# A change to a kernel

A Trainium2 kernel in Tile. Each change is traced through the code before it is run; then its result is given, and at the end why.

## The inputs

From the reference program:

~~~python
D_MODEL = 1024
BATCH = 1
SEQ = 1024
DEPTH = 1
N_ATT_HEADS = 4
ATT_DK = 64
ATT_DV = 2 * ATT_DK
ATT_QK_W = N_ATT_HEADS * 2 * ATT_DK
ATT_V_W = N_ATT_HEADS * ATT_DV
Q_BLOCK = 128
CHUNK = 128
SGU_GROUPS = 4
SGU_GROUP_DIM = 128
SGU_W = SGU_GROUPS * SGU_GROUP_DIM
IN_W = 2 * ATT_QK_W + ATT_V_W + 2 * SGU_W
BRANCH_W = ATT_V_W + SGU_W
N_EXPERTS = 16
CAP_FACTOR = 2
D_FF_EXPERT = 2048
EPS = 1e-6
kernel_name = "hybrid_diffattn_sgu_ec_moe_encoder"
_drawn_inputs = setup_inputs
def setup_inputs(seed: int = 0) -> dict:
    key = jax.random.key(seed)
    ks = jax.random.split(key, 24)
    f32 = jnp.float32
    L, D = DEPTH, D_MODEL
    nrm = lambda k, shape, scale: jax.random.normal(k, shape, f32) * scale
    return {
        "x": jax.random.normal(ks[0], (BATCH, SEQ, D), f32),
        "norm_mix_g": 1.0 + nrm(ks[1], (L, D), 0.02),
        "w_in": nrm(ks[2], (L, D, IN_W), D ** -0.5),
        "w_gate": nrm(ks[3], (L, D, 2 * D), D ** -0.5),
        "b_gate": nrm(ks[4], (L, 2 * D), 0.02),
        "lam_q1": nrm(ks[5], (L, ATT_DK), 0.1),
        "lam_k1": nrm(ks[6], (L, ATT_DK), 0.1),
        "lam_q2": nrm(ks[7], (L, ATT_DK), 0.1),
        "lam_k2": nrm(ks[8], (L, ATT_DK), 0.1),
        "subln_g": 1.0 + nrm(ks[9], (L, ATT_DV), 0.02),
        "sgu_ln_g": 1.0 + nrm(ks[10], (L, SGU_W), 0.02),
        "sgu_ln_b": nrm(ks[11], (L, SGU_W), 0.02),
        "sgu_w": nrm(ks[12], (L, SGU_GROUPS, CHUNK, CHUNK), CHUNK ** -0.5),
        "sgu_b": 1.0 + nrm(ks[13], (L, SGU_GROUPS, CHUNK), 0.02),
        "w_branch": nrm(ks[14], (L, BRANCH_W, D), (BRANCH_W // 2) ** -0.5),
        "w_out": nrm(ks[15], (L, D, D), D ** -0.5),
        "norm_ffn_g": 1.0 + nrm(ks[16], (L, D), 0.02),
        "w_router": nrm(ks[17], (L, D, N_EXPERTS), D ** -0.5),
        "w_e_gate": nrm(ks[18], (L, N_EXPERTS, D, D_FF_EXPERT), D ** -0.5),
        "w_e_up": nrm(ks[19], (L, N_EXPERTS, D, D_FF_EXPERT), D ** -0.5),
        "w_e_down": nrm(ks[20], (L, N_EXPERTS, D_FF_EXPERT, D), D_FF_EXPERT ** -0.5),
        "final_norm_g": 1.0 + nrm(ks[21], (D,), 0.02),
    }
def setup_inputs(seed=0):
    import zlib
    import numpy as np
    out = dict(_drawn_inputs(seed))
    spreads = {}
    factors = {'b_gate': 8.0,
     'lam_q1': 8.0,
     'lam_k2': 3.091,
     'subln_g': 5.011,
     'sgu_ln_g': 6.726,
     'sgu_ln_b': 7.367,
     'sgu_b': 7.644,
     'norm_ffn_g': 4.49,
     'final_norm_g': 2.749}
    for name, (base, spread) in spreads.items():
        noise = np.random.default_rng([zlib.crc32(name.encode()), seed]).standard_normal(out[name].shape)
        drawn = base * np.exp(spread * noise) if base else spread * noise
        out[name] = __import__('jax').numpy.asarray(drawn.astype(out[name].dtype))
    for name, factor in factors.items():
        out[name] = (out[name] * factor).astype(out[name].dtype)
    return out
~~~

## The kernel

This version passes the check below. Lines that stand in the diff are not repeated here, as marked.

~~~python
import math
from contextlib import ExitStack
import concourse.bass as bass
import concourse.tile as tile
from concourse import mybir
from concourse._compat import with_exitstack
F32 = mybir.dt.float32
F32R = mybir.dt.float32r
BF = mybir.dt.bfloat16
I32 = mybir.dt.int32
AF = mybir.ActivationFunctionType
OP = mybir.AluOpType
AX = mybir.AxisListType
S, D = 1024, 1024
H = 4
# ... lines 16 to 22 stand in the diff
    return ap.bitcast(F32)
@with_exitstack
def block_kernel(ctx, tc, x, wpre, wexp, cols, rows, sguw, out):
    nc = tc.nc
    ctx.enter_context(tc.manual_schedule())
# ... lines 28 to 57 stand in the diff
            state["load"] += 1
        while state["split"] <= min(i + sa, NPIECE - 1):
            split(state["split"])
            state["split"] += 1
    def take(i):
        return hi.pop(i), lo.pop(i)
    colt = cst.tile([128, 33 + 128], F32, name="colt")
    nc.gpsimd.dma_start(colt, cols)
    g_mix, b_gate, g_sub, g_ffn = colt[:, 0:8], colt[:, 8:24], colt[:, 24:25], colt[:, 25:33]
    w_r = colt[:, 33:161].rearrange("p (k e) -> p k e", k=8)
    ramp = cst.tile([128, 128], F32, name="ramp")
    nc.gpsimd.iota(ramp, pattern=[[1, 128]], base=0, channel_multiplier=-1,
                   allow_small_or_imprecise_dtypes=True)
    ident = cst.tile([128, 128], F32, name="ident")
    nc.vector.tensor_scalar(ident, ramp, 0.0, None, op0=OP.is_equal)
    tri = cst.tile([128, 128], BF, name="tri")
    nc.vector.tensor_scalar(tri, ramp, 0.0, None, op0=OP.is_ge)
    ones_b = cst.tile([128, 128], BF, name="ones_b")
    nc.vector.memset(ones_b, 1.0)
    ones_f = cst.tile([128, 128], F32, name="ones_f")
    nc.vector.memset(ones_f, 1.0)
    slots_f = cst.tile([128, 128], F32, name="slots_f")
    nc.gpsimd.iota(slots_f, pattern=[[1, 128]], base=1, channel_multiplier=0,
                   allow_small_or_imprecise_dtypes=True)
    stat = cst.tile([128, 8, 8], F32, name="stat")
    acc_d = drm.tile([S, D], F32, name="acc_d")
    h2_d = drm.tile([S, D], F32, name="h2_d")
    gate_d = drm.tile([16, 128, 1024], F32, name="gate_d")
    stk_d = drm.tile([10, 128, 1024], F32R, name="stk_d")
    def bcast_row(t, lo_, n):
        nc.gpsimd.dma_start(t, bass.AP(tensor=rows.tensor, offset=rows.offset + lo_, ap=[[0, 128], [1, n]]))
    def rstd_of(dst, ssq, n, eng=None):
        nc.vector.tensor_scalar(dst, ssq, 1.0 / n, EPS, op0=OP.mult, op1=OP.add)
        nc.vector.reciprocal(dst, dst)
        nc.scalar.activation(dst, dst, AF.Sqrt)
    xt = []
    for t in range(8):
        v = slot([128, 1024], F32, "x")
        nc.sync.dma_start(v, x[t * 128:(t + 1) * 128, :])
# ... lines 97 to 116 stand in the diff
                nc.tensor.transpose(p[:, j * 128:(j + 1) * 128], xt[4 * n + j][:, k * 128:(k + 1) * 128], ident)
            h_, l_ = hT[k][0][:, n * 512:(n + 1) * 512], hT[k][1][:, n * 512:(n + 1) * 512]
            nc.scalar.activation(h_, p, AF.Copy, scale=g_mix[:, k:k + 1])
            nc.vector.scalar_tensor_tensor(l_, p, g_mix[:, k:k + 1], f32(h_), op0=OP.mult, op1=OP.subtract)
    def gemm_t(p, w, rh, halves=(0, 1), cut=lambda w, k: w[:, k * 128:(k + 1) * 128], nk=8):
        wh, wl = w
        for ns in (halves if isinstance(halves[0], tuple) else (halves,)):
            for k in range(nk):
                rhh, rhl = rh[k]
                for a, b, first, last in ((wh, rhh, k == 0, False), (wh, rhl, False, False),
                                          (wl, rhh, False, k == nk - 1)):
                    for n in ns:
                        mm(p[:, n * 512:(n + 1) * 512], cut(a, k), b[:, n * 512:(n + 1) * 512],
                           start=first, stop=last)
    def gemm_n(p, lhs, ws):
        for k in range(8):
            lh, ll = lhs(k)
            wh, wl = ws[k // 2]
            wh, wl = wh[:, (k % 2) * 512:(k % 2 + 1) * 512], wl[:, (k % 2) * 512:(k % 2 + 1) * 512]
# ... lines 136 to 155 stand in the diff
        p = pbig("psn")
        v = slot([128, 2, 512], F32, "sn")
        for j in range(2):
            t = 2 * tp + j
            gemm_n(p[:, j * 512:(j + 1) * 512], col_tok(t), ws)
            nc.scalar.activation(v[:, j], p[:, j * 512:(j + 1) * 512], AF.Gelu, accum_out=stat[:, 2, t:t + 1])
            nc.vector.tensor_scalar(stat[:, 3, t:t + 1], stat[:, 2, t:t + 1], -1.0 / 512, None, op0=OP.mult)
            nc.vector.tensor_scalar(v[:, j], v[:, j], stat[:, 3, t:t + 1], None, op0=OP.add)
            jk = slot([128, 512], F32, "junk")
            nc.scalar.activation(jk, v[:, j], AF.Square, accum_out=stat[:, 4, t:t + 1])
        sn.append(v)
    ws = None
    rstd_of(stat[:, 5, :], stat[:, 4, :], 512)
    for t in range(8):
        v = sn[t // 2][:, t % 2]
        nc.vector.scalar_tensor_tensor(v, v, stat[:, 5, t:t + 1], lng[:, 0], op0=OP.mult, op1=OP.mult)
        nc.vector.tensor_add(v, v, lng[:, 1])
    lam = cst.tile([128, 4], F32, name="lam")
    lj = cst.tile([128, 64], F32, name="lj")
    for j in range(2):
        o = 512 + 128 * j
        nc.vector.scalar_tensor_tensor(lj, sgub[:, o:o + 64], 1.0, sgub[:, o + 64:o + 128], op0=OP.mult,
                                       op1=OP.mult, accum_out=lam[:, j:j + 1])
    def gate_block(b):
        advance(PG + b, SA, RA)
        p = pbig("pg")
        gemm_t(p, take(PG + b), hT)
        g = slot([128, 1024], F32, "gst")
        nc.scalar.activation(g, p, AF.Sigmoid, bias=b_gate[:, b:b + 1])
        nc.gpsimd.dma_start(gate_d[b], g)
    for b in range(2):
        gate_block(b)
    bT = uT
    for g in range(4):
        p = pbig("pz")
        for c in range(8):
            mm(p[:, c * 128:(c + 1) * 128], sn[c // 2][:, c % 2, g * 128:(g + 1) * 128], swt[:, g, :],
               start=True, stop=True)
        z = slot([128, 8, 128], F32, "z")
        nc.vector.tensor_tensor(z, p.rearrange("p (c t) -> p c t", c=8),
                                sgub[:, None, g * 128:(g + 1) * 128].to_broadcast([128, 8, 128]), op=OP.add)
        nc.vector.tensor_mul(uT[g], uT[g], z.rearrange("p c t -> p (c t)"))
    for b in range(2, 16):
        gate_block(b)
# ... lines 200 to 206 stand in the diff
        p = pbig("pv")
        for j in range(2):
            gemm_n(p[:, j * 512:(j + 1) * 512], col_tok(2 * tp + j), ws)
        vh, vl = slot([128, 2, 512], F32R, "vh"), slot([128, 2, 512], F32R, "vl")
        pr = p.rearrange("p (a c) -> p a c", a=2)
        nc.scalar.activation(vh, pr, AF.Copy)
        nc.vector.tensor_sub(vl, pr, f32(vh))
        vv.append((vh, vl))
    ws = None
    stk = {}
    for h in range(H):
        Q = [slot([128, 1024], F32R, f"Q{c}") for c in range(2)]
        K = [slot([128, 1024], F32R, f"K{c}") for c in range(2)]
        LQ = slot([128, 1024], F32R, "LQ")
        LK = slot([128, 1024], F32R, "LK")
        for j, (dst, lw, sc) in enumerate(((Q, LQ, 0.125), (K, LK, 1.0))):
            advance(PQK + 2 * h + j, SA, RA)
            p = pbig("pqk")
            gemm_t(p, take(PQK + 2 * h + j), hT)
            for c in range(2):
                r, o = slice(64 * c, 64 * c + 64), slice(64 - 64 * c, 128 - 64 * c)
                nc.scalar.activation(dst[c][r], p[r], AF.Copy, scale=sc)
                nc.vector.scalar_tensor_tensor(lw[r], p[r], sc, f32(dst[c][r]), op0=OP.mult, op1=OP.subtract)
                nc.gpsimd.dma_start(dst[c][o], dst[c][r] if j == 0 else lw[r])
        st = [Q[0], Q[1], K[0], K[1], LQ]
        if h >= 2:
            for j in range(5):
                nc.gpsimd.dma_start(stk_d[(h - 2) * 5 + j], st[j])
# ... lines 235 to 255 stand in the diff
            r = slice(64 * c, 64 * c + 64)
            qs = slice(qt * 128, qt * 128 + 128)
            for n in range(2):
# ... lines 259 to 321 stand in the diff
        nc.scalar.activation(bh, bT[g], AF.Copy)
        nc.vector.tensor_sub(bl, bT[g], f32(bh))
        bhl.append((bh, bl))
    bT = uT = None
# ... lines 326 to 342 stand in the diff
    def gate_in(b):
        g = slot([128, 1024], F32, "gin")
        nc.sync.dma_start(g, gate_d[b])
        return g
    mx = []
    for dt in range(8):
        if dt % 2 == 0:
            advance(PBS + dt // 2, SA, RA)
            w = take(PBS + dt // 2)
        m = gate_in(8 + dt)
        p = pbig("pys")
        gemm_t(p, w, bhl, nk=4, cut=lambda w, k, o=(dt % 2) * 512: w[:, o + k * 128:o + (k + 1) * 128])
        nc.vector.tensor_mul(m, m, p)
        mx.append(m)
        if dt % 2 == 0:
            subln(dt // 2)
    oT = bhl = None
    mT = []
    for dt in range(8):
        if dt % 2 == 0:
            advance(PBA + dt // 2, SA, RA)
            w = take(PBA + dt // 2)
        ga = gate_in(dt)
        p = pbig("pya")
        gemm_t(p, w, ahl, nk=4, cut=lambda w, k, o=(dt % 2) * 512: w[:, o + k * 128:o + (k + 1) * 128])
        nc.vector.tensor_mul(ga, ga, p)
        nc.vector.tensor_add(ga, ga, mx[dt])
        mx[dt] = None
        mh, ml = slot([128, 1024], F32R, "mh"), slot([128, 1024], F32R, "ml")
        nc.scalar.activation(mh, ga, AF.Copy)
        nc.vector.tensor_sub(ml, ga, f32(mh))
        mT.append((mh, ml))
    ahl = None
    gfb = slot([128, 1024], F32, "gfb")
# ... lines 377 to 384 stand in the diff
    def sorted_list(src):
        dst = sml.tile([16, 128], F32, name="srt", bufs=2)
        cur = src
        for r in range(16):
            nc.vector.max(dst[:, 8 * r:8 * r + 8], cur)
            if r < 15:
                nx = sml.tile([16, 128], F32, name="srw", bufs=2)
                nc.vector.match_replace(nx, dst[:, 8 * r:8 * r + 8], cur, -3.0e38)
                cur = nx
        return dst
    def bitonic(m):
        d = 64
        while d:
            nx = sml.tile([16, 128], F32, name="bit", bufs=3)
            a = m.rearrange("p (b two d) -> p b two d", two=2, d=d)
            b = nx.rearrange("p (b two d) -> p b two d", two=2, d=d)
            nc.vector.tensor_tensor(b[:, :, 0], a[:, :, 0], a[:, :, 1], op=OP.max)
            nc.vector.tensor_tensor(b[:, :, 1], a[:, :, 0], a[:, :, 1], op=OP.min)
# ... lines 403 to 409 stand in the diff
        ts = slice(t * 128, t * 128 + 128)
        for k in range(8):
            (mh, ml), (wh, wl) = mT[k], wo[k]
            for a, b, f, l in ((mh, wh, k == 0, False), (mh, wl, False, False), (ml, wh, False, k == 7)):
                for n in range(2):
# ... lines 415 to 432 stand in the diff
        nc.vector.tensor_reduce(rs[:, 2:3], pl, axis=AX.X, op=OP.max)
        nc.vector.scalar_tensor_tensor(rs[:, 3:4], rs[:, 2:3], -1.0, rs[:, 1:2], op0=OP.mult, op1=OP.mult)
# ... lines 435 to 440 stand in the diff
        row = sml.tile([16, 128], F32, name="row", bufs=2)
        nc.vector.tensor_scalar(row, pt, sg, None, op0=OP.mult)
        srt = sorted_list(row)
        if t == 0:
            topv = srt
        else:
            m = sml.tile([16, 128], F32, name="bit", bufs=3)
            nc.vector.scalar_tensor_tensor(m, srt, -1.0, topv, op0=OP.mult, op1=OP.max)
            if t < 7:
# ... lines 450 to 456 stand in the diff
    nc.vector.tensor_copy(thb, pth)
    thbb = thb[:, None, :].to_broadcast([128, 8, 16])
    gt = cst.tile([128, 8, 16], BF, name="gt")
    eq = cst.tile([128, 8, 16], BF, name="eq")
    nc.vector.tensor_tensor(eq, aff, thbb, op=OP.is_equal)
    nc.vector.tensor_tensor(gt, aff, thbb, op=OP.is_gt)
    def prefix(p, m, last):
        mm(p, tri, m, start=True, stop=False)
        for t in range(1, 8):
            mm(p[:, t:, :], ones_b, m[:, t - 1:t, :].to_broadcast([128, 8 - t, 16]), start=False,
               stop=last and t == 7)
    pc = psml("pc", (128, 8, 16))
    prefix(pc, eq, False)
    for t in range(8):
        mm(pc, ones_b, gt[:, t:t + 1, :].to_broadcast([128, 8, 16]), start=False, stop=(t == 7))
    sel = cst.tile([128, 8, 16], BF, name="sel")
    nc.vector.scalar_tensor_tensor(sel, pc, float(CAP), eq, op0=OP.is_le, op1=OP.mult)
    nc.vector.tensor_add(sel, sel, gt)
    pc2 = psml("pc2", (128, 8, 16))
    prefix(pc2, sel, True)
    slotm = cst.tile([128, 8, 16], F32, name="slotm")
    nc.vector.tensor_tensor(slotm, pc2, sel, op=OP.mult)
    aux = cst.tile([128, 8, 16, 5], BF, name="aux")
    tmp = cst.tile([128, 8, 16], F32, name="auxt")
    nc.gpsimd.iota(aux[:, :, :, 0], pattern=[[1, 8], [0, 16]], base=0, channel_multiplier=0,
                   allow_small_or_imprecise_dtypes=True)
    nc.gpsimd.iota(aux[:, :, :, 1], pattern=[[0, 8], [0, 16]], base=0, channel_multiplier=1,
                   allow_small_or_imprecise_dtypes=True)
    nc.vector.tensor_copy(aux[:, :, :, 2], aff)
    nc.vector.tensor_tensor(tmp, aff, aux[:, :, :, 2], op=OP.subtract)
    nc.vector.tensor_copy(aux[:, :, :, 3], tmp)
    nc.vector.tensor_tensor(aux[:, :, :, 4], tmp, aux[:, :, :, 3], op=OP.subtract)
    IDX, GV, XS, XT, HT, GU = {}, {}, {}, {}, {}, {}
    def prep(e):
        oh = slot([128, 8, 128], BF, "oh")
        nc.vector.tensor_tensor(oh, slots_f[:, None, :].to_broadcast([128, 8, 128]),
                                slotm[:, :, e:e + 1].to_broadcast([128, 8, 128]), op=OP.is_equal)
        pa = psml("pa", (128, 8))
        for t in range(8):
            mm(pa[:, 0:5], oh[:, t, :], aux[:, t, e, :], start=(t == 0), stop=(t == 7))
        ax = sml.tile([128, 8], F32, name="ax", bufs=3)
        nc.vector.tensor_copy(ax[:, 0:5], pa[:, 0:5])
        idx = sml.tile([128, 1], I32, name="idx", bufs=3)
        nc.vector.scalar_tensor_tensor(idx, ax[:, 0:1], 128.0, ax[:, 1:2], op0=OP.mult, op1=OP.add)
        nc.vector.tensor_add(ax[:, 5:6], ax[:, 2:3], ax[:, 3:4])
        nc.vector.tensor_add(ax[:, 6:7], ax[:, 5:6], ax[:, 4:5])
        xs = slot([128, 1024], F32, "xs")
        nc.gpsimd.indirect_dma_start(out=xs, out_offset=None, in_=h2_d[:, :],
                                     in_offset=bass.IndirectOffsetOnAxis(ap=idx[:, :1], axis=0))
        IDX[e], GV[e], XS[e] = idx, ax[:, 6:7], xs
    def xst(e):
        xh, xl = slot([128, 8, 128], F32R, "xh"), slot([128, 8, 128], F32R, "xl")
        for j in range(2):
            pt = psml("pxs", (128, 4, 128))
            for k in range(4):
                nc.tensor.transpose(pt[:, k, :], XS[e][:, (4 * j + k) * 128:(4 * j + k + 1) * 128], ident)
            js = slice(4 * j, 4 * j + 4)
            nc.scalar.activation(xh[:, js], pt, AF.Copy)
            nc.vector.tensor_sub(xl[:, js], pt, f32(xh[:, js]))
# ... lines 516 to 526 stand in the diff
                for n in range(2):
                    mm(p[:, n * 512:(n + 1) * 512], a[:, k, :], b[:, n * 512:(n + 1) * 512], start=f, stop=l)
        hh = slot([128, 2, 512], F32, "hh")
        nc.scalar.activation(hh[:, 0], p[:, 0:512], AF.Silu)
# ... lines 531 to 544 stand in the diff
        base = NPRE + (e * 4 + q) * 12 + 8
        for f in range(4):
            advance(base + f, MSA, MRA)
            wh, wl = take(base + f)
            st, en = q == 0 and f == 0, q == 3 and f == 3
            for a, b, s_, l in ((0, wh, st, False), (0, wl, False, False), (1, wh, False, en)):
                for n in range(2):
                    mm(p[:, n * 512:(n + 1) * 512], ht[:, a, f, :], b[:, n * 512:(n + 1) * 512],
                       start=s_, stop=l)
        if q == 3:
            y = slot([128, 1024], F32, "y")
            nc.scalar.activation(y, p, AF.Copy, scale=GV[e])
            nc.gpsimd.indirect_dma_start(out=acc_d[:, :], out_offset=bass.IndirectOffsetOnAxis(
# ... lines 558 to 575 stand in the diff
    for t in range(8):
        ts = slice(t * 128, t * 128 + 128)
        v = slot([128, 1024], F32, "fx")
        nc.sync.dma_start(v, acc_d[ts, :])
        j = slot([128, 1024], F32, "fj")
        rs = sml.tile([128, 8], F32, name="rs", bufs=3)
        nc.scalar.activation(j, v, AF.Square, accum_out=rs[:, 0:1])
# ... lines 583 to 588 stand in the diff
    w_in, w_gate, w_br, w_out = a["w_in"][0], a["w_gate"][0], a["w_branch"][0], a["w_out"][0]
    def cols(w):
        return [b.reshape(8, 128, 128).transpose(1, 0, 2).reshape(128, 1024)
                for b in np.split(w, w.shape[1] // 128, axis=1)]
    def wide(w):
        return [w[256 * j:256 * j + 256].reshape(2, 128, 512).transpose(1, 0, 2).reshape(128, 1024)
                for j in range(4)]
    def branch(w):
        v = w.reshape(4, 128, 4, 2, 128).transpose(2, 1, 3, 0, 4)
        return [v[j].reshape(128, 1024) for j in range(4)]
    q, k, v, u, s = (w_in[:, 512 * j:512 * j + 512] for j in range(5))
    qk = [m for pair in zip(cols(q), cols(k)) for m in pair]
    pre = cols(u) + wide(s) + cols(w_gate) + wide(v) + qk + branch(w_br[512:]) + branch(w_br[:512]) \
        + [w_out[128 * j:128 * j + 128] for j in range(8)]
    wpre = np.stack(pre)
    ex = np.empty((E, 4, 12, 128, 1024), w_out.dtype)
    gate, up, down = a["w_e_gate"][0], a["w_e_up"][0], a["w_e_down"][0]
    ex[:, :, :8, :, :512] = gate.reshape(E, 8, 128, 4, 512).transpose(0, 3, 1, 2, 4)
    ex[:, :, :8, :, 512:] = up.reshape(E, 8, 128, 4, 512).transpose(0, 3, 1, 2, 4)
    ex[:, :, 8:] = down.reshape(E, 4, 4, 128, 1024)
    colv = np.concatenate([a["norm_mix_g"][0].reshape(8, 128).T, a["b_gate"][0].reshape(16, 128).T,
                           a["subln_g"][0].reshape(1, 128).T, a["norm_ffn_g"][0].reshape(8, 128).T,
                           a["w_router"][0].reshape(8, 128, 16).transpose(1, 0, 2).reshape(128, 128)], axis=1)
    rowv = np.concatenate([a["sgu_ln_g"][0], a["sgu_ln_b"][0], a["sgu_b"][0].reshape(-1),
                           a["lam_q1"][0], a["lam_k1"][0], a["lam_q2"][0], a["lam_k2"][0],
                           a["norm_ffn_g"][0], a["final_norm_g"]])
    sguw = a["sgu_w"][0].transpose(2, 0, 1)
    return [("x", a["x"][0]), ("wpre", wpre), ("wexp", ex.reshape(E * 48, 128, 1024)), ("cols", colv),
            ("rows", rowv), ("sguw", sguw)]
def kernel(**inputs):
    import numpy as _np
    import concourse.bacc as _bacc
    from concourse.bass_utils import run_bass_kernel_spmd as _run
    nc = _bacc.Bacc("TRN2", target_bir_lowering=False, num_devices=1)
    arrays, args = {}, []
    for name, a in _pack(inputs):
        a = _np.ascontiguousarray(a)
        arrays[name] = a
        args.append(nc.dram_tensor(name, a.shape, mybir.dt.from_np(a.dtype), kind="ExternalInput").ap())
    args.append(nc.dram_tensor("out_0", (S, D), F32, kind="ExternalOutput").ap())
    with tile.TileContext(nc) as tc:
        block_kernel(tc, *args)
    r = _run(nc, [arrays], core_ids=[0])
    return r.results[0]["out_0"].reshape(1, S, D)
~~~

## The check

Each version is built for the chip and then run in the instruction-level simulator with its race detector on. The run must end, and the outputs must be finite and agree with the reference within bounds. A version can fail by a data race, a semaphore race, a deadlock, NaN or inf, wrong values, a read of memory that it has not written, or a refusal by the build. The simulator fills memory that was never written with NaN and refuses most reads of bytes that still belong to an earlier tile. Tile gives a tile its slot at its first write; tiles of one tag take their slots in the order in which the code first writes them, while other ready work may be reordered; a deadlock over slots is found when the kernel is built. The race detector takes semaphore waits and drains, with what follows from them, as order. Queue order serves between TensorE's matmuls and transposes, except in the row-tile case below; on another engine it does not order a compute instruction's write after an earlier compute instruction's read, whatever the distance. It also counts as data races, when nothing orders them, two engines on one PSUM bank and 32-partition quadrant, reads included; two matmuls from different row tiles of one tiling mode into one bank and quadrant; and two Pool instructions in which different Q7 cores both read or both write the same 16 partitions, the cores being counted from each operand's start partition. A wait on an engine's compute instruction covers its earlier compute instructions. Most reads of SBUF or PSUM bytes last written under another tensor's name are refused, padding included.

## Change 1, to the kernel above

~~~diff
--- before.py
+++ after.py
@@ -16,7 +16,8 @@
 E, CAP = 16, 128
 EPS = 1e-6
 LAMBDA_INIT = 0.2
-NSLOT = 46
+NSLOT = 37
+NEXTRA = 10
 PU, PS_, PG, PV, PQK, PBS, PBA, PO = 0, 4, 8, 24, 28, 36, 40, 44
 NPRE = 52
 def f32(ap):
@@ -28,30 +29,39 @@
     cst = ctx.enter_context(tc.tile_pool(name="cst", bufs=1))
     big = ctx.enter_context(tc.tile_pool(name="big", bufs=1))
     sml = ctx.enter_context(tc.tile_pool(name="sml", bufs=2))
+    ext = ExitStack()
+    extra = {"pool": ext.enter_context(tc.tile_pool(name="ext0", bufs=1))}
     psp = ctx.enter_context(tc.tile_pool(name="psp", bufs=1, space=bass.MemoryType.PSUM))
     drm = ctx.enter_context(tc.tile_pool(name="drm", bufs=1, space=bass.MemoryType.DRAM))
     def slot(shape, dt, name):
         return big.tile(shape, dt, name=name, tag="s", bufs=NSLOT)
+    def slot2(shape, dt, name):
+        return extra["pool"].tile(shape, dt, name=name, tag="s2", bufs=NEXTRA)
     def pbig(name, shape=(128, 1024)):
         return psp.tile(list(shape), F32, name=name, tag="P", bufs=3)
     def psml(name, shape=(128, 512)):
         return psp.tile(list(shape), F32, name=name, tag="t", bufs=2)
     mm = nc.tensor.matmul
     raw, hi, lo = {}, {}, {}
-    state = {"load": 0, "split": 0}
+    state = {"load": 0, "split": 0, "live2": 0}
+    where = {0: False, 1: False}
     NPIECE = NPRE + E * 48
     def load(i):
-        t = slot([128, 1024], F32, "raw")
+        in2 = i >= NPRE and state["live2"] < NEXTRA
+        state["live2"] += in2
+        where[i] = in2
+        t = (slot2 if in2 else slot)([128, 1024], F32, "raw")
         src = wpre[i] if i < NPRE else wexp[i - NPRE]
         nc.sync.dma_start(t, src)
         raw[i] = t
     def split(i):
-        h = slot([128, 1024], F32R, "whi")
+        h = (slot2 if PO <= i < NPRE else slot)([128, 1024], F32R, "whi")
         l = slot([128, 1024], F32R, "wlo")
         r = raw.pop(i)
         nc.scalar.activation(h, r, AF.Copy)
         nc.vector.tensor_sub(l, r, f32(h))
         hi[i], lo[i] = h, l
+        state["live2"] -= where.pop(i)
     def advance(i, sa, ra):
         while state["load"] <= min(i + ra, NPIECE - 1):
             load(state["load"])
@@ -97,20 +107,17 @@
         xt.append(v)
         if t == 3:
             load(0)
-            state["load"] = 1
-    lng = slot([128, 2, 512], F32, "lng")
-    bcast_row(lng, 0, 1024)
-    sgub = slot([128, 768], F32, "sgub")
-    bcast_row(sgub, 1024, 768)
-    swt = slot([128, 4, 128], F32, "swt")
-    nc.gpsimd.dma_start(swt, sguw)
-    hT = [(slot([128, 1024], F32R, "hTh"), slot([128, 1024], F32R, "hTl")) for _ in range(8)]
-    def prep_half(n):
+            load(1)
+            state["load"] = 2
+    hT = [((slot2 if k < 5 else slot)([128, 1024], F32R, "hTh"), (slot2 if k < 5 else slot)([128, 1024], F32R, "hTl"))
+          for k in range(8)]
+    def norm_x(n):
         for t in range(4 * n, 4 * n + 4):
             j = slot([128, 1024], F32, "junk")
             nc.scalar.activation(j, xt[t], AF.Square, accum_out=stat[:, 0, t:t + 1])
             rstd_of(stat[:, 1, t:t + 1], stat[:, 0, t:t + 1], D)
             nc.vector.tensor_scalar(xt[t], xt[t], stat[:, 1, t:t + 1], None, op0=OP.mult)
+    def turn_x(n):
         for k in range(8):
             p = psml("pT") if k % 2 else pbig("pTb", (128, 512))
             for j in range(4):
@@ -136,20 +143,38 @@
             mm(p, lh, wh, start=(k == 0), stop=False)
             mm(p, lh, wl, start=False, stop=False)
             mm(p, ll, wh, start=False, stop=(k == 7))
-    SA, RA = 1, 3
-    prep_half(0)
-    prep_half(1)
+    SA, RA = 2, 5
+    norm_x(0)
+    turn_x(0)
+    advance(PU, 1, 1)
+    w0, w1 = take(PU), take(PU + 1)
+    pu0, pu1 = pbig("pu"), pbig("pu")
+    gemm_t(pu0, w0, hT, halves=(0,))
+    norm_x(1)
+    gemm_t(pu1, w1, hT, halves=(0,))
+    turn_x(1)
+    lng = slot([128, 2, 512], F32, "lng")
+    bcast_row(lng, 0, 1024)
+    sgub = slot([128, 768], F32, "sgub")
+    bcast_row(sgub, 1024, 768)
+    swt = slot([128, 4, 128], F32, "swt")
+    nc.gpsimd.dma_start(swt, sguw)
     uT = []
     for b in range(4):
-        advance(PU + b, SA, RA)
-        p = pbig("pu")
-        gemm_t(p, take(PU + b), hT, halves=((0,), (1,)) if b < 1 else (0, 1))
+        if b < 2:
+            p = (pu0, pu1)[b]
+            gemm_t(p, (w0, w1)[b], hT, halves=(1,))
+        else:
+            advance(PU + b, SA, RA)
+            p = pbig("pu")
+            gemm_t(p, take(PU + b), hT)
         u = slot([128, 1024], F32, "uT")
         nc.scalar.activation(u, p, AF.Gelu)
         uT.append(u)
+    xt = w0 = w1 = None
     def col_tok(t):
         return lambda k: (hT[k][0][:, t * 128:(t + 1) * 128], hT[k][1][:, t * 128:(t + 1) * 128])
-    advance(PS_, 3, 4)
+    advance(PS_, 4, 6)
     ws = [take(PS_ + j) for j in range(4)]
     sn = []
     for tp in range(4):
@@ -200,7 +225,7 @@
     nc.scalar.activation(lam[:, 0:2], lam[:, 0:2], AF.Exp)
     nc.vector.tensor_sub(lam[:, 2:3], lam[:, 1:2], lam[:, 0:1])
     nc.vector.tensor_scalar(lam[:, 2:3], lam[:, 2:3], -LAMBDA_INIT, None, op0=OP.add)
-    advance(PV, 3, 4)
+    advance(PV, 4, 6)
     ws = [take(PV + j) for j in range(4)]
     vv = []
     for tp in range(4):
@@ -235,21 +260,20 @@
         else:
             stk[h] = st
     hT = None
+    ext.close()
+    att = ExitStack()
+    attp = att.enter_context(tc.tile_pool(name="attp", bufs=1))
     oT = []
     steps = [(h, qt) for h in range(H) for qt in range(8)]
-    SC, PR, AA, AT, BIAS, ZZ = {}, {}, {}, {}, {}, {}
-    tabi = cst.tile([128, 1920], F32, name="tabi")
-    nc.gpsimd.iota(tabi, pattern=[[1, 1920]], base=-896, channel_multiplier=-1,
+    PR, AA, AT, ZZ = {}, {}, {}, {}
+    tabs = attp.tile([128, 1920], F32, name="tabs")
+    nc.gpsimd.iota(tabs, pattern=[[1, 1920]], base=-896, channel_multiplier=-1,
                    allow_small_or_imprecise_dtypes=True)
-    nc.scalar.activation(tabi, tabi, AF.Abs)
-    tabs = tabi
-    def st1(i):
+    nc.scalar.activation(tabs, tabs, AF.Abs)
+    ssq = cst.tile([128, 32], F32, name="ssq")
+    def scores(i):
         h, qt = steps[i]
-        if qt == 0:
-            nc.scalar.activation(tabs, tabs, AF.Copy, scale=0.25 if h else -0.25)
         Q0, Q1, K0, K1, LQ = stk[h]
-        zz = sml.tile([128, 8], F32, name="zz", bufs=4)
-        ZZ[i] = zz
         PR[i] = []
         for c, (Qc, Kc) in enumerate(((Q0, K0), (Q1, K1))):
             p = pbig("pS")
@@ -259,63 +283,107 @@
                 ns = slice(n * 512, n * 512 + 512)
                 mm(p[:, ns], Qc[:, qs], Kc[:, ns], start=True, stop=False)
                 mm(p[:, ns], LQ[r, qs], Kc[r, ns], start=False, stop=True)
-            s = slot([128, 1024], F32, "sc")
-            nc.vector.tensor_tensor_reduce(s, p, tabs[:, 896 - qt * 128:1920 - qt * 128], 1.0, -3.0e38,
-                                           op0=OP.add, op1=OP.max, accum_out=zz[:, c:c + 1])
-            nc.vector.tensor_scalar(zz[:, 2 + c:3 + c], zz[:, c:c + 1], -1.0, None, op0=OP.mult)
-            nc.scalar.activation(s, s, AF.Exp, bias=zz[:, 2 + c:3 + c], accum_out=zz[:, 4 + c:5 + c])
-            PR[i].append(s)
-    def st2(i):
-        zz = ZZ.pop(i)
-        p0, p1 = PR.pop(i)
+            PR[i].append(p)
+    def biasmax(i, c):
+        h, qt = steps[i]
+        if c == 0:
+            if qt == 0:
+                nc.scalar.activation(tabs, tabs, AF.Copy, scale=0.25 if h else -0.25)
+            ZZ[i] = sml.tile([128, 8], F32, name="zz", bufs=4)
+        zz = ZZ[i]
+        s = slot([128, 1024], F32, "sc")
+        nc.vector.tensor_tensor_reduce(s, PR[i][c], tabs[:, 896 - qt * 128:1920 - qt * 128], 1.0, -3.0e38,
+                                       op0=OP.add, op1=OP.max, accum_out=zz[:, c:c + 1])
+        nc.vector.tensor_scalar(zz[:, 2 + c:3 + c], zz[:, c:c + 1], -1.0, None, op0=OP.mult)
+        PR[i][c] = s
+    def expo(i, c):
+        zz, s = ZZ[i], PR[i][c]
+        nc.scalar.activation(s, s, AF.Exp, bias=zz[:, 2 + c:3 + c], accum_out=zz[:, 4 + c:5 + c])
+    def recips(i):
+        zz = ZZ[i]
         nc.vector.reciprocal(zz[:, 6:8], zz[:, 4:6])
         nc.vector.tensor_scalar(zz[:, 7:8], zz[:, 7:8], lam[:, 2:3], None, op0=OP.mult)
-        nc.scalar.activation(p0, p0, AF.Copy, scale=zz[:, 6:7])
-        nc.vector.scalar_tensor_tensor(p0, p1, zz[:, 7:8], p0, op0=OP.mult, op1=OP.add)
+        nc.scalar.activation(PR[i][0], PR[i][0], AF.Copy, scale=zz[:, 6:7])
+    def combine(i):
+        p0, p1 = PR.pop(i)
+        nc.vector.scalar_tensor_tensor(p0, p1, ZZ.pop(i)[:, 7:8], p0, op0=OP.mult, op1=OP.add)
         AA[i] = p0
-    def st3(i):
+    def turn(i):
+        a = AA[i]
+        p = pbig("pA", (128, 8, 128))
+        for k in range(8):
+            nc.tensor.transpose(p[:, k, :], a[:, k * 128:(k + 1) * 128], ident)
+        AA[i] = p
+    def a_hi(i):
+        qt = steps[i][1]
+        if qt % 4 == 0:
+            AT[0] = attp.tile([128, 8, 512], F32R, name="aTh", bufs=1)
+            AT[1] = attp.tile([128, 8, 512], F32R, name="aTl", bufs=1)
+        q4 = (qt % 4) * 128
+        nc.scalar.activation(AT[0][:, :, q4:q4 + 128], AA[i], AF.Copy)
+    def a_lo(i):
+        q4 = (steps[i][1] % 4) * 128
+        nc.vector.tensor_sub(AT[1][:, :, q4:q4 + 128], AA.pop(i), f32(AT[0][:, :, q4:q4 + 128]))
+    def av(i):
         h, qt = steps[i]
-        a = AA.pop(i)
-        if qt % 4 == 0:
-            AT[0] = [slot([128, 2, 512], F32R, "aTh") for _ in range(4)]
-            AT[1] = [slot([128, 2, 512], F32R, "aTl") for _ in range(4)]
-        q4 = (qt % 4) * 128
+        if qt % 4 != 3:
+            return
+        if qt == 3:
+            oT.append(slot([128, 1024], F32, "oT"))
+        p = psml("pO")
+        hs = slice(h * 128, h * 128 + 128)
+        for k in range(8):
+            vh, vl = vv[k // 2][0][:, k % 2, hs], vv[k // 2][1][:, k % 2, hs]
+            ah, al = AT[0][:, k, :], AT[1][:, k, :]
+            mm(p, vh, ah, start=(k == 0), stop=False)
+            mm(p, vl, ah, start=False, stop=False)
+            mm(p, vh, al, start=False, stop=(k == 7))
+        o = oT[h][:, (qt // 4) * 512:(qt // 4) * 512 + 512]
+        nc.scalar.activation(o, p, AF.Copy)
+        sq = slot([128, 512], F32, "sq")
+        nc.scalar.activation(sq, p, AF.Square)
+        p2 = psml("pq", (128, 4))
         for j in range(4):
-            p = psml("pA")
-            for kk in range(2):
-                k = 2 * j + kk
-                nc.tensor.transpose(p[:, kk * 128:(kk + 1) * 128], a[:, k * 128:(k + 1) * 128], ident)
-            pr = p[:, 0:256].rearrange("p (a q) -> p a q", a=2)
-            th, tl = AT[0][j][:, :, q4:q4 + 128], AT[1][j][:, :, q4:q4 + 128]
-            nc.scalar.activation(th, pr, AF.Copy)
-            nc.vector.tensor_sub(tl, pr, f32(th))
-        if qt % 4 == 3:
-            if qt == 3:
-                oT.append(slot([128, 1024], F32, "oT"))
-            p = psml("pO")
-            hs = slice(h * 128, h * 128 + 128)
-            for k in range(8):
-                vh, vl = vv[k // 2][0][:, k % 2, hs], vv[k // 2][1][:, k % 2, hs]
-                ah, al = AT[0][k // 2][:, k % 2, :], AT[1][k // 2][:, k % 2, :]
-                mm(p, vh, ah, start=(k == 0), stop=False)
-                mm(p, vh, al, start=False, stop=False)
-                mm(p, vl, ah, start=False, stop=(k == 7))
-            nc.scalar.activation(oT[h][:, (qt // 4) * 512:(qt // 4) * 512 + 512], p, AF.Copy)
-            if qt == 7:
-                stk.pop(h)
-                if h < 2:
-                    stk[h + 2] = [slot([128, 1024], F32R, f"ST{j}") for j in range(5)]
-                    for j in range(5):
-                        nc.gpsimd.dma_start(stk[h + 2][j], stk_d[h * 5 + j])
+            mm(p2[:, j:j + 1], sq[:, j * 128:(j + 1) * 128], ones_f[:, 0:1], start=True, stop=True)
+        nc.vector.tensor_copy(ssq[:, h * 8 + (qt // 4) * 4:h * 8 + (qt // 4) * 4 + 4], p2)
+        if qt == 7:
+            stk.pop(h)
+            if h < 2:
+                stk[h + 2] = [slot([128, 1024], F32R, f"ST{j}") for j in range(5)]
+                for j in range(5):
+                    nc.gpsimd.dma_start(stk[h + 2][j], stk_d[h * 5 + j])
     n = len(steps)
-    for i in range(-1, n + 1):
+    scores(0)
+    biasmax(0, 0)
+    expo(0, 0)
+    biasmax(0, 1)
+    expo(0, 1)
+    for i in range(n + 1):
+        if i > 0:
+            av_i = i - 2
+        if i < n:
+            recips(i)
         if i + 1 < n:
-            st1(i + 1)
-        if 0 <= i < n:
-            st2(i)
-        if 0 <= i - 1 < n:
-            st3(i - 1)
+            scores(i + 1)
+        if i > 0:
+            turn(i - 1)
+        if i + 1 < n:
+            biasmax(i + 1, 0)
+            expo(i + 1, 0)
+            biasmax(i + 1, 1)
+        if i > 0:
+            a_hi(i - 1)
+        if i + 1 < n:
+            expo(i + 1, 1)
+        if i < n:
+            combine(i)
+        if i > 0:
+            a_lo(i - 1)
+            av(i - 1)
     vv = None
+    att.close()
+    moe = ExitStack()
+    extra["pool"] = moe.enter_context(tc.tile_pool(name="ext1", bufs=1))
     bhl = []
     for g in range(4):
         bh, bl = slot([128, 1024], F32R, "bh"), slot([128, 1024], F32R, "bl")
@@ -326,17 +394,15 @@
     g_sub8 = cst.tile([128, 1], F32, name="g_sub8")
     nc.vector.tensor_scalar(g_sub8, g_sub, 1.0 - LAMBDA_INIT, None, op0=OP.mult)
     ahl = []
+    rstd_of(ssq, ssq, 128)
     def subln(h):
         ah, al = slot([128, 1024], F32R, "ah"), slot([128, 1024], F32R, "al")
         sq = slot([128, 1024], F32, "sq")
-        nc.scalar.activation(sq, oT[h], AF.Square)
         p = pbig("pss")
-        for n in range(2):
-            mm(p[:, n * 512:(n + 1) * 512], ones_f, sq[:, n * 512:(n + 1) * 512], start=True, stop=True)
-        nc.vector.tensor_scalar(sq, p, 1.0 / 128, EPS, op0=OP.mult, op1=OP.add)
-        nc.vector.reciprocal(sq, sq)
-        nc.scalar.activation(sq, sq, AF.Sqrt)
-        nc.vector.scalar_tensor_tensor(sq, oT[h], g_sub8, sq, op0=OP.mult, op1=OP.mult)
+        for j in range(8):
+            nc.tensor.transpose(p[:, j * 128:(j + 1) * 128], ssq[:, h * 8 + j:h * 8 + j + 1].to_broadcast([128, 128]),
+                                ident)
+        nc.vector.scalar_tensor_tensor(sq, oT[h], g_sub8, p, op0=OP.mult, op1=OP.mult)
         nc.scalar.activation(ah, sq, AF.Copy)
         nc.vector.tensor_sub(al, sq, f32(ah))
         ahl.append((ah, al))
@@ -377,8 +443,14 @@
     bcast_row(gfb, 1792, 1024)
     wr = cst.tile([128, 8, 16], F32, name="wr")
     nc.vector.tensor_tensor(wr, w_r, g_ffn[:, :, None].to_broadcast([128, 8, 16]), op=OP.mult)
-    advance(PO, 7, 8)
+    advance(PO, 7, 7)
     wo = [take(PO + k) for k in range(8)]
+    state["live2"] += 8
+    def prefetch(n):
+        for _ in range(n):
+            load(state["load"])
+            state["load"] += 1
+    prefetch(6)
     aff = cst.tile([128, 8, 16], F32, name="aff")
     topv = None
     theta = cst.tile([16, 1], F32, name="theta")
@@ -403,7 +475,8 @@
             m = nx
             d //= 2
         return m
-    for t in range(8):
+    X2, RS = {}, {}
+    def out_mm(t):
         xr = slot([128, 1024], F32, "xr")
         nc.sync.dma_start(xr, x[t * 128:(t + 1) * 128, :])
         p = pbig("po")
@@ -415,18 +488,28 @@
                     mm(p[:, n * 512:(n + 1) * 512], a[:, ts], b[:, n * 512:(n + 1) * 512], start=f, stop=l)
         nc.vector.tensor_add(xr, xr, p)
         nc.gpsimd.dma_start(acc_d[ts, :], xr)
+        X2[t] = xr
+    def norm2(t):
+        ts = slice(t * 128, t * 128 + 128)
+        xr = X2[t]
         h2 = slot([128, 1024], F32, "h2")
         rs = sml.tile([128, 8], F32, name="rs", bufs=3)
         nc.scalar.activation(h2, xr, AF.Square, accum_out=rs[:, 0:1])
         rstd_of(rs[:, 1:2], rs[:, 0:1], D)
         nc.vector.scalar_tensor_tensor(h2, xr, rs[:, 1:2], gfb, op0=OP.mult, op1=OP.mult)
         nc.gpsimd.dma_start(h2_d[ts, :], h2)
+        RS[t] = rs
+    RT = {}
+    def route_a(t):
+        xr = X2[t]
         xT = slot([128, 8, 128], F32, "xT")
-        for j in range(2):
-            pt = psml("pxT", (128, 4, 128))
-            for k in range(4):
-                nc.tensor.transpose(pt[:, k, :], xr[:, (4 * j + k) * 128:(4 * j + k + 1) * 128], ident)
-            nc.scalar.activation(xT[:, 4 * j:4 * j + 4, :], pt, AF.Copy)
+        pt = pbig("pxT", (128, 8, 128))
+        for k in range(8):
+            nc.tensor.transpose(pt[:, k, :], xr[:, k * 128:(k + 1) * 128], ident)
+        nc.scalar.activation(xT, pt, AF.Copy)
+        RT[t] = xT
+    def route_b(t):
+        rs, xT = RS.pop(t), RT.pop(t)
         pl = psml("pl", (128, 16))
         for k in range(8):
             mm(pl, xT[:, k, :], wr[:, k, :], start=(k == 0), stop=(k == 7))
@@ -435,6 +518,9 @@
         nc.scalar.activation(aff[:, t, :], pl, AF.Exp, bias=rs[:, 3:4], scale=rs[:, 1:2], accum_out=rs[:, 4:5])
         nc.vector.reciprocal(rs[:, 5:6], rs[:, 4:5])
         nc.vector.tensor_scalar(aff[:, t, :], aff[:, t, :], rs[:, 5:6], None, op0=OP.mult)
+        RT[t] = None
+    def route_c(t):
+        nonlocal topv
         pt = psml("paT", (16, 128))
         nc.tensor.transpose(pt, aff[:, t, :], ident)
         sg = 1.0 if t == 0 else -1.0
@@ -450,7 +536,21 @@
                 topv = bitonic(m)
             else:
                 nc.vector.tensor_reduce(theta, m, axis=AX.X, op=OP.min)
+    for t in range(10):
+        if t < 8:
+            out_mm(t)
+        if 1 <= t < 9:
+            route_a(t - 1)
+            norm2(t - 1)
+            if t == 8:
+                route_b(7)
+        if 2 <= t:
+            if t < 9:
+                route_b(t - 2)
+            route_c(t - 2)
     mT = wo = None
+    state["live2"] -= 8
+    prefetch(16)
     pth = psml("pth", (128, 16))
     nc.tensor.transpose(pth, theta.to_broadcast([16, 128]), ident[:16, :16])
     thb = cst.tile([128, 16], F32, name="thb")
@@ -516,11 +616,13 @@
         XS.pop(e)
         XT[e] = (xh, xl)
     MSA, MRA = 6, 24
-    def gu(e, q):
+    def gu(e, q, mid):
         xh, xl = XT[e]
         p = pbig("pgu")
         base = NPRE + (e * 4 + q) * 12
         for k in range(8):
+            if k == 4:
+                mid()
             advance(base + k, MSA, MRA)
             wh, wl = take(base + k)
             for a, b, f, l in ((xh, wh, k == 0, False), (xh, wl, False, False), (xl, wh, False, k == 7)):
@@ -531,14 +633,17 @@
         nc.vector.tensor_mul(hh[:, 1], hh[:, 0], p[:, 512:1024])
         HT[e, q] = hh
     Y = {}
-    def down(e, q):
-        hh = HT.pop((e, q))
+    def turn_h(e, q):
+        hh = HT[e, q]
         pt = psml("pht", (128, 4, 128))
         for f in range(4):
             nc.tensor.transpose(pt[:, f, :], hh[:, 1, f * 128:(f + 1) * 128], ident)
         ht = slot([128, 2, 4, 128], F32R, "ht")
         nc.scalar.activation(ht[:, 0], pt, AF.Copy)
         nc.vector.tensor_sub(ht[:, 1], pt, f32(ht[:, 0]))
+        HT[e, q] = ht
+    def down(e, q):
+        ht = HT.pop((e, q))
         if q == 0:
             Y[e] = pbig("py")
         p = Y[e]
@@ -558,18 +663,23 @@
                 ap=IDX[e][:, :1], axis=0), in_=y, in_offset=None, compute_op=OP.add)
             Y.pop(e)
     prep(0)
+    advance(NPRE, 3, 24)
     xst(0)
     prev = None
     for e in range(E):
         for q in range(4):
-            gu(e, q)
-            if q == 0 and e + 1 < E:
-                prep(e + 1)
-            if q == 2 and e + 1 < E:
-                xst(e + 1)
+            def mid():
+                if prev:
+                    turn_h(*prev)
+                if q == 2 and e + 1 < E:
+                    xst(e + 1)
+                if q == 0 and e + 1 < E:
+                    prep(e + 1)
+            gu(e, q, mid)
             if prev:
                 down(*prev)
             prev = (e, q)
+    turn_h(*prev)
     down(*prev)
     gn = slot([128, 1024], F32, "gn")
     bcast_row(gn, 2816, 1024)
@@ -583,6 +693,7 @@
         rstd_of(rs[:, 1:2], rs[:, 0:1], D)
         nc.vector.scalar_tensor_tensor(j, v, rs[:, 1:2], gn, op0=OP.mult, op1=OP.mult)
         nc.scalar.dma_start(out[ts, :], j)
+    moe.close()
 def _pack(inputs):
     import numpy as np
     a = {k: np.asarray(v) for k, v in inputs.items()}
~~~

### Trace

1. Hunks in order.
- Constants: tag "s" goes from 46 to 37 slots; new tag "s2" with 10 slots of 4 KiB.
- Pools: `ext0` opens after `sml`, before `psp` and `drm`; `slot2` draws from `extra["pool"]`.
- `load`/`split`: expert raw pieces go to s2 while `live2 < 10`; `whi` of pieces 44..51 go to s2.
- Prologue: pieces 0 and 1 load early; `hT[0..4]` in s2; `pu0`, `pu1` (tag P) are half filled before `turn_x(1)`; lookahead grows to 2/5 and 4/6.
- Attention: `ext.close()`, pool `attp` with `tabs`, `aTh`, `aTl`; `pA` in tag P; `pq` in tag t; new `ssq`; new loop order.
- `subln`: transposes of broadcast `ssq` columns.
- Output phase: `prefetch(6)`, pipelined routing, `pxT` in tag P, `prefetch(16)`.
- Experts: `mid()` at k == 4, `turn_h`, `advance(NPRE, 3, 24)`, `moe.close()`.

2. SBUF space. s: 37×4 = 148 KiB. With ext0 or ext1: 188 KiB, against 184 plus `tabi` (7680 B) = 191.5 KiB before. With `attp`: 7680 + 16384 + 16384 = 40448 B, under 40960. The total shrinks, provided `attp` and `ext1` reuse the space that closed before them. `ext0` closes while `psp` and `drm` stay open; those are other memories, so SBUF order stays last-in first-out.

3. Tag P (3 slots) in the prologue. `turn_x(0)` uses four `pTb`, each freed after its ACT copy and DVE subtract. `pu0` and `pu1` then hold two slots until their Gelu. In `turn_x(1)`, even k takes `pTb` through the one free slot; its readers do not depend on `pu`. Slow, but no cycle. Half 0 of `pu0` is one bank and half 1 another, each with its own `start=True` at k == 0. `hT` half 0 is fully written by `turn_x(0)` before the read.

4. Tag s, prologue. xt 8, raw 0 and 1, junk 1, `hT[5..7]` 6: 17. Splits add 4 and free 2. `lng`, `sgub`, `swt` add 3. At b=2, `advance(2,2,5)` loads 2..7 and splits 2..4: at most 8+6+3+2+6+6+4 = 35, and xt are dead by then. s2 holds exactly ten `hT` tiles.

5. Tag s at V. Base: hT 6, uT 4, `lng`/`sgub`/`swt` at most 3 = 13. After `advance(23,2,5)` pieces 24, 25 are split and 26..28 raw. `advance(24,4,6)`: pieces 24..28 split 10, raw 29, 30: 25. Eight `vv` tiles: 33. `ws` then free 8: 25, of which the three small tiles are dead: 22.

6. Tag s at QK. Base hT 6, uT 4, vv 8 = 18. h=0: `advance(28,2,5)` split 28..30 (6), raw 31..33 (3), transient +1; Q0, Q1, LQ: 30. j=1: split 29..31, raw 32..34, K0, K1, LK: 18+9+6 = 33, LK dies: 32. After piece 29 is consumed: base 18, stk 5, split 30, 31 (4), raw 32..34 (3) = 30.

7. h=1, j=0. `advance(30,2,5)` loads 35 (31), splits 32 (33, then 32). Gemm frees piece 30: 30. Q0, Q1, LQ: 33. j=1: load 36 (34), split 33 (36, then 35), gemm frees piece 31 (33), K0, K1, LK: 36, LK dies after its DMAs: 35. Held: 18+10+4+3 = 35.

8. h=2, j=0. Is a 38th slot needed? `advance(32,2,5)` loads 37: 36. `split(34)` writes `whi` (37), then `wlo` needs a slot. Does anything free one? Pieces 32 hi and lo free after `gemm_t(p, take(32), hT)`, whose inputs are already split; its PSUM tile `pqk` has free slots. Under `tc.manual_schedule()` the DVE subtract stands ahead of later DVE work, but the gemm is TensorE only and waits on no later DVE or ACT instruction. It runs, frees 2, `wlo(34)` is written (36), raw 34 dies (35). The wait resolves.

9. Continuing h=2. Held after step 8: 18+10, split 33, 34 (4), raw 35..37 (3) = 35. First writes in order: `Q[0]` by ACT (36), `LQ` by DVE (37), then `Q[1]` at c=1 by `nc.scalar.activation(dst[c][r], p[r], ...)` needs slot 38. What can free one? Pieces 33 hi/lo are read by `gemm_t(p, take(33), hT)`, the next TensorE work. Its operands are ready: piece 33 was split at h=1. Its tile `pqk` needs a P slot: the h=2, j=0 tile holds one, the two earlier ones are released. So the gemm runs without waiting on `split(35)`, and frees 2. `Q[1]` is written: 36.

10. h=2, j=1. Load 38: 37. `split(35)` needs `whi`. Held: base 18, stk 10, Q0, Q1, LQ 3, split 34 (2), raw 35..38 (4) = 37. What frees? Piece 34 is read by the h=3, j=0 gemm. Its `pqk` needs a P slot: the h=2, j=0 tile is released once `Q[1]` and `LQ` are written, h=2, j=1 holds one, so a slot is free. That gemm runs and frees 2: 35. `whi(35)` 36, `wlo(35)` 37, raw 35 dies: 36.

11. Still h=2, j=1. `K[0]` is written: 37. `LK` is next, by `nc.vector.scalar_tensor_tensor(lw[r], ...)`. Held: 18, stk 10, Q0, Q1, LQ, K0 4, split 35 (2), raw 36..38 (3) = 37. The h=3, j=1 gemm reads piece 35. P slots: h=2 j=1 and h=3 j=0 hold two, the third is free. It runs and frees 2: 35. `LK` 36, `K[1]` 37. LK dies after its DMAs, and the `stk_d` stores free five: 31.

12. The count in step 5 treats `lng`, `swt`, `sgub` as dead. `sgub` is last read in the `z` add, `lng` in the `sn` loop, `swt` in `pz`; all precede V. The DMAs in step 11 sit on the Pool queue in order; the stores of Q0, Q1 could also go earlier only after K0's half copy, which waits on `LK`, and that resolved. h=3: base 28, raw 36..38, load 39, split 36: 33; Q, LQ: 36; load 40: 37. `split(37)` needs `whi`. Held: uT 4, vv 8, stk 10, Q0, Q1, LQ 3, split 36 (2), raw 37..40 (4), hT 6. All gemms reading `hT` have already run, so its 6 slots free: 31. It closes, and K0, K1, LK fit.

13. Attention. Tag s: uT 4, vv 8, stk 10, split 36, 37 (4), raw 38..40 (3) = 29, plus `sc` up to 4–5, oT up to 4, `sq`. ST reloads follow `stk.pop`, after the last `scores` of that head. At h=1, qt=7: 24 + oT 2 + sc 4 + 5 reload fits. Tag P per trip: two `pS`, then `pA`; `biasmax` frees both `pS` before `a_hi`/`a_lo`. `combine(i-1)` precedes `turn(i-1)`. `tabs` rescale comes after the previous head's last `biasmax`. `a_lo` depends on `a_hi`; both `pO` readers are ACT.

14. `subln`. `pq[:, j]` holds Σ over dv for token (qt//4)·512 + j·128 + partition; column h·8+j of `ssq` matches token block j. The transpose spreads it across partitions. All 32 columns are written before `rstd_of`.

15. Output phase. s2: 8 `whi`; `live2` = 8, so two of six prefetches land there: 10. Tag s: mT 16, wlo 8, gfb 1, raw 4 = 29; xr up to 3–4, xT 2, h2 1: about 36. `rs` bufs 3 holds two. `route_b(7)` before `route_b(6)` uses separate `RS`, `RT` entries. Loads 52..73, then `advance(52,3,24)` to 76: 10 in s2, 15 in s.

16. Experts. Tag P: `pgu` live at `mid`, `py` live, third free. `turn_h(prev)` precedes `down(prev)`; the last pair is turned explicitly.

17. Weighing. No certain fault follows. The riskiest place is tag s at h=2, where 37 slots fill three times; each is closed by the next `gemm_t(p, take(...), hT)` releasing a split pair. The build's handling of such waits is the residual risk. A pass is forecast.

Verdict before the run: it passes the check (chance of passing: 60 in 100).

### Result

The version passed the check.

## Why change 1 passed

A near version deadlocked:

~~~text
DeadlockException: Deadlock detected!
Tile raw_5994 (needed by I-5995, InstDMACopy from kernel.py::51) is waiting for a slot of tag 's2' of pool 'ext1' (bufs=10); all of that tag's slots are held by raw_5954, raw_5958, raw_5962, raw_5966, raw_5970, raw_5974, raw_5978, raw_5982, raw_5986, raw_5990.
If the tiles on a line above must be live at the same time, raise bufs= for their tag or give some of them another tag.
  line 726, in kernel: with tile.TileContext(nc) as tc:
~~~

From that version to this one:

~~~diff
--- before.py
+++ after.py
@@ -44,8 +44,12 @@
     mm = nc.tensor.matmul
     raw, hi, lo = {}, {}, {}
-    state = {"load": 0, "split": 0}
+    state = {"load": 0, "split": 0, "live2": 0}
+    where = {0: False, 1: False}
     NPIECE = NPRE + E * 48
     def load(i):
-        t = (slot2 if i >= NPRE and i % 2 else slot)([128, 1024], F32, "raw")
+        in2 = i >= NPRE and state["live2"] < NEXTRA
+        state["live2"] += in2
+        where[i] = in2
+        t = (slot2 if in2 else slot)([128, 1024], F32, "raw")
         src = wpre[i] if i < NPRE else wexp[i - NPRE]
         nc.sync.dma_start(t, src)
@@ -58,4 +62,5 @@
         nc.vector.tensor_sub(l, r, f32(h))
         hi[i], lo[i] = h, l
+        state["live2"] -= where.pop(i)
     def advance(i, sa, ra):
         while state["load"] <= min(i + ra, NPIECE - 1):
@@ -439,6 +444,12 @@
     wr = cst.tile([128, 8, 16], F32, name="wr")
     nc.vector.tensor_tensor(wr, w_r, g_ffn[:, :, None].to_broadcast([128, 8, 16]), op=OP.mult)
-    advance(PO, 7, 8)
+    advance(PO, 7, 7)
     wo = [take(PO + k) for k in range(8)]
+    state["live2"] += 8
+    def prefetch(n):
+        for _ in range(n):
+            load(state["load"])
+            state["load"] += 1
+    prefetch(6)
     aff = cst.tile([128, 8, 16], F32, name="aff")
     topv = None
@@ -539,4 +550,6 @@
             route_c(t - 2)
     mT = wo = None
+    state["live2"] -= 8
+    prefetch(16)
     pth = psml("pth", (128, 16))
     nc.tensor.transpose(pth, theta.to_broadcast([16, 128]), ident[:16, :16])
@@ -651,4 +664,5 @@
             Y.pop(e)
     prep(0)
+    advance(NPRE, 3, 24)
     xst(0)
     prev = None
~~~

The change holds because tag `s2` never has more than ten tiles outstanding in code order. The rule comes from the section on the check and from the message. A tile takes its slot at its first write, and a raw tile frees it only when `split` has read it.

`advance` issues all loads before any split. In the near version `i >= NPRE and i % 2` picked the pool, and `advance(base + k, MSA, MRA)` with `MRA` 24 loads up to piece 76. Odd pieces 53 to 75 number twelve. The message shows ten raw tiles holding `s2` and `raw_5994` waiting, likely piece 73. The freeing splits likely wait behind loads 74 and 76 of tag `s`, which follow 73 on the sync queue.

Here `in2 = i >= NPRE and state["live2"] < NEXTRA` sends the overflow to `s`, and `state["live2"] -= where.pop(i)` returns the count. `state["live2"] += 8` covers the eight `whi` tiles, so only 52 and 53 enter; after `-= 8`, pieces 58 to 65 follow. Of 25 raw tiles, 10 sit in `s2` and 15 in `s`.

The earlier kernel had the same lookahead, but all 25 fitted its one 46-slot tag. A chip run: not run.

The trace in hindsight. Step 15 decided it: "10 in s2, 15 in s" recounts correctly, though it left the steady state untraced, and step 17 ranked tag s as riskier.

False steps:
- Step 6, "Q0, Q1, LQ: 30": piece 28 is consumed first, so 28. Likewise "18+9+6 = 33" and "LK dies: 32": piece 29 is consumed before `K[0]` is written, so 31 and 30.
- Step 11, "frees 2: 35": that gemm is also the last reader of `hT`, so eight free, giving 29; the counts 36, 37 and 31 after it are each six too high.
- Step 12, "load 40: 37": without `hT`, 31, so `split(37)` does not wait; the 33 and 36 before it are also six too high.
- Step 17, "fill three times": steps 8 to 11 show four waits.

Step 2 guessed that closed pools are reused; steps 8 to 11 guessed that TensorE runs ahead under `tc.manual_schedule()`. The pass shows that the space fitted and the build found no slot deadlock.

To carry over. When a prefetch loop that issues all loads before the consuming step is split over two tags, count per tag the tiles first written before the first release, other tenants of the tag included, and compare each count with that tag's `bufs`.
